# A change to a kernel

A Trainium2 kernel in raw Bass. Each change is traced through the code before it is run; then its result is given, and at the end why.

## The inputs

From the reference program:

~~~python
D_MODEL = 1024
BATCH = 1
SEQ = 512
DEPTH = 2
N_META = 16
BLOCK = 128
WINDOW = 128
RET_HEADS = 8
RET_QK_DIM = D_MODEL // 16
RET_V_DIM = D_MODEL // 8
ATT_Q_HEADS = 8
ATT_KV_HEADS = 2
ATT_GROUP = ATT_Q_HEADS // ATT_KV_HEADS
ATT_HEAD_DIM = D_MODEL // 16
ROPE_DIM = ATT_HEAD_DIM // 4
ROPE_THETA = 500000.0
XPOS_THETA = 10000.0
D_FF = 4 * D_MODEL
EPS = 1e-6
NEG_INF = -1e30
RET_QK = RET_HEADS * RET_QK_DIM
RET_V = RET_HEADS * RET_V_DIM
ATT_Q = ATT_Q_HEADS * ATT_HEAD_DIM
ATT_KV = ATT_KV_HEADS * ATT_HEAD_DIM
SPLITS = (RET_QK, RET_QK, RET_V, RET_V, ATT_Q, ATT_KV, ATT_KV, D_MODEL, D_MODEL)
D_IN = sum(SPLITS)
DEPTH_2 = 1
CHUNK = 64
MEM_LEN = 256
CONV_W = 4
GDN_HEADS = 4
GDN_DK = 128
GDN_DV = 128
GDN_QK = GDN_HEADS * GDN_DK
GDN_VD = GDN_HEADS * GDN_DV
LRU_DIM = D_MODEL // 2
LRU_BLOCKS = 8
LRU_BW = LRU_DIM // LRU_BLOCKS
LRU_C = 8.0
MIX_DIM = GDN_VD + LRU_DIM
IN_SPLITS = (3 * GDN_QK, GDN_VD, GDN_HEADS, GDN_HEADS, LRU_DIM, LRU_DIM)
XA_HEADS = 4
def setup_inputs(seed=0):
    out = dict(first_inputs(seed))
    for name, value in second_inputs(seed + 1).items():
        if name != "x":
            out[name + "_2"] = value
    return out
def setup_inputs(seed=0):
    import zlib
    import numpy as np
    out = dict(_drawn_inputs(seed))
    spreads = {}
    factors = {'attn_sink': 8.0,
     'gdn_norm_w_2': 5.519,
     'lru_conv_b_2': 5.298,
     'lru_ba_2': 8.0,
     'lru_bx_2': 8.0,
     'norm_xattn_w_2': 8.0,
     'norm_mem_w_2': 8.0,
     'norm_ffn_w_2': 10.461}
    for name, (base, spread) in spreads.items():
        noise = np.random.default_rng([zlib.crc32(name.encode()), seed]).standard_normal(out[name].shape)
        drawn = base * np.exp(spread * noise) if base else spread * noise
        out[name] = __import__('jax').numpy.asarray(drawn.astype(out[name].dtype))
    for name, factor in factors.items():
        out[name] = (out[name] * factor).astype(out[name].dtype)
    return out
~~~

## The kernel

This version passes the check below. Parts that the changes do not touch are left out, as marked.

~~~python
import concourse.bass as bass
from concourse import mybir
from contextlib import ExitStack
D, TT, NM = 1024, 528, 16
C_OFF, N = {}, 0
for _n, _w in [("ident", 128), ("ones", 128), ("onesm", 128), ("eps", 1), ("iota", 128),
               ("cosR", 528), ("sinR", 528), ("cosA", 528), ("sinA", 528), ("rel", 928),
               ("mA", 416), ("mB", 272), ("mC", 144), ("sel", 4)]:
    C_OFF[_n] = (N, _w)
    N += _w
C_W = N
C_S = 513
MHW = 8 * 528 + C_S + 112 + 130
STAGE = 28480
ME_OFF = 128 + 4 * 2048
XU_OFF = 3072 + 3 * 512 + 8 * 512 + 4 * 512
# ... lines 17 to 23 left out
LOW = -3.0e38
class Progress:
    def __init__(self, name, sem, known, seen):
        self.name, self.sem, self.n, self.known, self.seen = name, sem, 0, known, seen
    def tick(self, *event):
        self.n += 1
        if event:
            self.mark(*event)
        return 1
    def mark(self, *event):
        self.seen[self.name, event] = self.n
    def at(self, *event):
        return self.known.get((self.name, event), 1)
class Ring:
    def __init__(self, name, bufs, engines, known, seen):
        self.name, self.engines, self.known, self.seen = name, {q.name: q for q in engines}, known, seen
# ... lines 40 to 47 left out
        slot[3] += 1
        self.seen[self.name, event] = (slot[0], slot[1], slot[3])
        return slot[0], back
    def of(self, *event):
        return self.known.get((self.name, event), self.slots[0])[0]
    def number(self, *event):
        return self.known.get((self.name, event), (0, 0, 1))[1]
    def turn(self, *event):
        return self.known.get((self.name, event), (0, 0, 1))[2]
    def give(self, q, *event):
        self.seen.setdefault((self.name, "back", event), []).append((q.name, q.n))
    def drop(self):
        self.i = -1
        return self.slots.pop()
    def add(self, slot):
        self.slots.append(slot)
def program(nc, A, out, known, seen):
    F, U32, FR = mybir.dt.float32, mybir.dt.uint32, mybir.dt.float32r
    ALU, ACT, AX = mybir.AluOpType, mybir.ActivationFunctionType, mybir.AxisListType
    MUL, ADD, SUB, MAX, MIN = ALU.mult, ALU.add, ALU.subtract, ALU.max, ALU.min
    ctx = ExitStack()
    with ctx:
        MH = ctx.enter_context(nc.sbuf_tensor("MH", [128, MHW], F))
        PSM = ctx.enter_context(nc.psum_tensor("PSM", [128, 8, 512], F))
        RAW = ctx.enter_context(nc.sbuf_tensor("RAW", [128, 3 * 1024], F))
        PARTS = ctx.enter_context(nc.sbuf_tensor("PARTS", [128, 4 * 2048], FR))
        with nc.sbuf_tensor("UF", [128, 16 * TT], F) as UF:
            pass
        UX = ctx.enter_context(nc.sbuf_tensor("UX", [128, 16 * TT], FR))
        with nc.sbuf_tensor("CN", [128, C_W - C_S], F) as CN:
            with (nc.sbuf_tensor("QK", [128, 24 * TT], F) as QK,
                  nc.sbuf_tensor("WK", [128, 11696], F) as WK):
                pass
            with (nc.sbuf_tensor("SG", [128, 16 * TT], F) as SG,
                  nc.sbuf_tensor("GOH", [128, 8 * TT], FR) as GOH,
                  nc.sbuf_tensor("GOL", [128, 8 * TT], FR) as GOL,
                  nc.sbuf_tensor("TM", [128, 3248], F) as TM,
                  nc.sbuf_tensor("OA", [128, 8 * TT], FR) as OA):
                pass
            with (nc.sbuf_tensor("HD", [128, 16 * TT], FR) as HD,
                  nc.sbuf_tensor("FY", [128, 8 * TT], F) as FY,
                  nc.sbuf_tensor("FT", [128, 7 * TT], F) as FT):
                pass
            with (nc.sbuf_tensor("HD2", [128, 16 * TT], F),
                  nc.sbuf_tensor("XL", [128, 8 * TT], FR) as XL):
                pass
        with (nc.sbuf_tensor("AB", [128, 128], FR) as AB,
              nc.sbuf_tensor("M", [128, STAGE - 128], F) as M):
            pass
        with nc.sbuf_tensor("LOW", [128, ME_OFF], F):
            with nc.sbuf_tensor("ME", [128, 4096], FR) as ME:
                pass
# ... lines 100 to 105 stand in the diff
            with nc.sbuf_tensor("HO", [128, 8192], FR) as HO:
                pass
        with nc.sbuf_tensor("LOWQ", [128, XU_OFF], F):
            with nc.sbuf_tensor("XU", [128, 8192], FR) as XU:
                pass
        Gd = nc.dram_tensor("gates_dram", (4, 128, 128, 64), F, kind="Internal").ap()
        Ad = nc.dram_tensor("acts_dram", (128, 128, 384), F, kind="Internal").ap()
        def sem(name):
            return ctx.enter_context(nc.semaphore(name))
        T, V, S, G = (Progress(n, sem(n), known, seen) for n in ("pe_done", "dve_done", "act_done", "pool_done"))
        def ring(name, bufs):
            return Ring(name, bufs, (T, V, S, G), known, seen)
        con_in, cn_in, mem_in, ab_in, keys_in, out_done = (
            sem(n) for n in ("con_in", "cn_in", "mem_in", "ab_in", "keys_in", "out_done"))
        h_in = [sem(f"h_in{k}") for k in range(8)]
        con2_in = sem("con2_in")
        ga_in = [sem(f"ga_in{i}") for i in range(4)]
# ... lines 123 to 129 stand in the diff
        def after_all(e, tag):
            for q in (T, V, S, G):
                e.wait_ge(q.sem, q.at("end", tag))
        at = [0]
        def place(n):
            a = at[0]
            at[0] += n
            assert at[0] <= STAGE, at[0]
            return a
        hT = [MH[:, k * TT:k * TT + TT] for k in range(8)]
        oS_ = 8 * TT
        oVec = oS_ + C_S
        oVec2 = oVec + 112
        T2 = 512
        uh_in = [UX[:, k * TT:k * TT + TT] for k in range(8)]
        ul_in = [UX[:, (8 + k) * TT:(8 + k) * TT + TT] for k in range(8)]
        uh = [UX[:, k * T2:k * T2 + T2] for k in range(8)]
        ul = [UX[:, (8 + k) * T2:(8 + k) * T2 + T2] for k in range(8)]
        ux = ((uh_in, ul_in), (uh, ul))
        con = {n: MH[:, oS_ + o:oS_ + o + w] if o < C_S else CN[:, o - C_S:o - C_S + w] for n, (o, w) in C_OFF.items()}
        eps = con["eps"]
        xT = [h[:, 16:] for h in hT]
        def vec(i, k):
            return MH[:, oVec + i * 8 + k:oVec + i * 8 + k + 1]
        def v2(o, n=1):
            return MH[:, oVec2 + o:oVec2 + o + n]
        ps = ring("ps", [0, 2, 4, 6])
        def pv(b, n, rows=128):
            return PSM[0:rows, b:b + 2, 0:264] if n == TT else PSM[0:rows, b, 0:n]
        def quarter(b, n, p):
            return PSM[p:p + 32, b:b + 2, 0:264] if n == TT else PSM[p:p + 32, b, 0:n]
        def fv(ap, n):
            return ap.rearrange("p (a b) -> p a b", a=2) if n == TT else ap
        def segs(n):
            return [(0, 0, 264), (1, 264, 528)] if n == TT else [(0, 0, n)]
        def gemm(e, b, lhs, rhs, n, rows=128):
            for s, lo, hi in segs(n):
                for k in range(len(lhs)):
                    m = e.matmul(PSM[0:rows, b + s, 0:hi - lo], lhs[k], rhs[k][:, lo:hi],
                                 start=(k == 0), stop=(k == len(lhs) - 1))
            return m
        def part(e, b, lhs, rhs, n, k, of):
            for s, lo, hi in segs(n):
                m = e.matmul(PSM[:, b + s, 0:hi - lo], lhs, rhs[:, lo:hi],
                             start=(k == 0), stop=(k == of - 1), skip_group_check=True)
            return m
        order, first = [], {}
        def stream(name, aps):
            first[name] = len(order)
            order.extend(aps)
        for l in range(2):
            w_, ro, ao = A["w_in"], A["w_ret_o"], A["w_att_o"]
# ... lines 182 to 242 left out
        def tile_pe(e, event, i, ws, xs, n, rows=128, ready=None, last=True):
# ... lines 244 to 251 left out
            for k in range(kk):
                if ready:
                    ready(k)
                for s_, lo, hi in segs(n):
                    dst = PSM[0:rows, b + s_, 0:hi - lo]
# ... lines 257 to 291 left out
        def rstd_act(e, tag, n, rs, scale, *done):
            e.preload_act_table(ACT.Ln)
            e.wait_ge(T.sem, T.at(done[0], tag, *done[1:]))
# ... lines 295 to 340 left out
        at[0] = 0
# ... lines 342 to 485 left out
        def in_dve(e, l):
# ... lines 487 to 545 left out
            if l == 0:
                y = sinks[0:64, 0:8].rearrange("p (h a) -> p h a", h=2)
                e.tensor_tensor(y, MH[0:64, oVec + 64:oVec + 72].rearrange("p (h a) -> p h a", h=2),
                                con["sel"][0:64].unsqueeze(1).to_broadcast([64, 2, 4]), MUL).then_inc(V.sem, V.tick())
# ... lines 550 to 552 left out
        def centred_dve(e, l, t):
            c = 256 * (t - 1)
            e.wait_ge(S.sem, S.at("tok", l, t, 3))
            for (r, j0, j1), m in zip(((16, 0, 1), (128, 1, 5)), means[t - 1]):
# ... lines 557 to 561 left out
                e.scalar_tensor_tensor(out=x, in0=y.unsqueeze(3).to_broadcast([r, j1 - j0, 2, 128]),
# ... lines 563 to 593 left out
        def decays_act(e, l, a):
            if a < 4:
# ... lines 596 to 599 left out
                e.activation(PF, con["iota"], ACT.Exp, bias=lgP2[:, 0, a:a + 1], scale=lgP2[:, 0, a:a + 1]).then_inc(
                    S.sem, S.tick())
                e.activation(PB, con["iota"], ACT.Exp, bias=nlB[:, a:a + 1], scale=lgP2[:, 1, a:a + 1]).then_inc(
# ... lines 603 to 757 left out
        def ret_dve(e, l):
            n = TT - 16 * l
            after_all(e, ("in", l))
            def keys_decayed(a):
# ... lines 762 to 765 left out
                def scaled(r, dst, src, dec, m):
                    e.tensor_tensor(dst[0:r].rearrange("p (j two d) -> p j two d", j=m, two=2),
                                    src.rearrange("p (j two d) -> p j two d", j=m, two=2),
                                    dec[0:r, 2 * a:2 * a + 2].unsqueeze(1).unsqueeze(3).to_broadcast([r, m, 2, 64]),
# ... lines 770 to 774 left out
            def decays(a):
# ... lines 776 to 784 left out
                for half in range(2):
                    e.scalar_tensor_tensor(out=sd[half].rearrange("p (j q) -> p j q", j=4),
                                           in0=PSM[:, ps.of("score", l, a) + half, :].rearrange("p (j q) -> p j q", j=4),
                                           scalar=0.125, in1=hs(DT, half).unsqueeze(1).to_broadcast([128, 4, 128]), op0=MUL,
                                           op1=MUL).then_inc(V.sem, V.tick("decay", l, a))
                ps.give(V, "score", l, a)
            def queries_decayed(a):
                def scaled(dst, src, p, m):
                    e.scalar_tensor_tensor(out=dst.rearrange("p (j q) -> p j q", j=m),
                                           in0=src.rearrange("p (j q) -> p j q", j=m), scalar=0.125,
                                           in1=p.unsqueeze(1).to_broadcast([128, m, p.shape[1]]), op0=MUL,
# ... lines 796 to 914 left out
                m.then_inc(T.sem, T.tick("at", l, s))
# ... lines 916 to 954 left out
                e.wait_ge(T.sem, T.at("at", l, s - 3))
# ... lines 956 to 961 left out
        def att_dve(e, l):
            st_ = steps(l)
            for s in range(len(st_) + 3):
                if s < len(st_):
# ... lines 966 to 971 left out
                    e.scalar_tensor_tensor(out=x[:, :, 0:o], in0=PSM[0:nq, b:b + 2, 0:o], scalar=0.125,
                                           in1=mask[0:nq, 0:o].unsqueeze(1).to_broadcast([nq, 2, o]), op0=MUL,
# ... lines 974 to 1000 left out
                    e.wait_ge(T.sem, T.at("at", l, s - 2))
# ... lines 1002 to 1039 left out
                    e.wait_ge(T.sem, T.at("at", l, s - 2))
# ... lines 1041 to 1507 left out
        at[0] = 128
        oq, ok, ov, oz, oxr, ogt = (place(2048) for _ in range(6))
        okt, ovt, owt, ost, oT = place(2048), place(2048), place(2048), place(512), place(10 * 512)
        at[0] = STAGE - 2048 - 416 - C2_W
# ... lines 1512 to 1544 left out
        lev = lambda n: c2["lev"][:, 64 * n:64 * n + 64].unsqueeze(1).to_broadcast([128, 4, 64])
# ... lines 1546 to 1549 left out
        identc = c2["identc"].unsqueeze(1).to_broadcast([128, 4, 64])
# ... lines 1551 to 1792 left out
        def mxp_dve(e):
# ... lines 1794 to 1851 left out
            e.tensor_tensor(c44(tm1), ab[:, :, 0:4], v2(125, 4).unsqueeze(1).to_broadcast([128, 4, 4]), ADD).then_inc(
# ... lines 1853 to 1864 left out
            e.scalar_tensor_tensor(out=c44(g), in0=c44(tm1), scalar=-1.0, in1=ea[:, 0:4].unsqueeze(1).to_broadcast([128, 4, 4]),
# ... lines 1866 to 2109 left out
                m.then_inc(T.sem, T.tick("to", j))
# ... lines 2111 to 2137 left out
        def gdn_dve(e):
# ... lines 2139 to 2143 left out
            def exponents(j):
# ... lines 2145 to 2147 left out
                e.tensor_tensor(hv(X), c2["negL"].unsqueeze(1).to_broadcast([128, 4, 128]), row, SUB).then_inc(
                    V.sem, V.tick("X", j))
                e.tensor_tensor(hv(N1), c2["negU"].unsqueeze(1).to_broadcast([128, 4, 128]), row, ADD).then_inc(
# ... lines 2151 to 2190 left out
                            e.wait_ge(T.sem, T.at("to", j))
# ... lines 2192 to 2248 left out
                e.wait_ge(T.sem, T.at("to", j))
# ... lines 2250 to 2278 left out
        def gdn_pool(e):
            def wide(x):
                return x.unsqueeze(2).to_broadcast([128, 4, 128])
# ... lines 2282 to 2361 left out
        def mxo_pool(e):
            pass
# ... lines 2364 to 2538 left out
                for u in (2 * t, 2 * t + 1):
                    s, y = scr[u % 4], tinyx[u % 4]
                    e.wait_ge(S.sem, S.at("xexp", u))
                    e.reciprocal(y[:, 2:3], y[:, 1:2]).then_inc(V.sem, V.tick())
                    e.wait_ge(V.sem, V.n)
                    e.tensor_scalar(s, s, y[:, 2:3], None, MUL).then_inc(V.sem, V.tick("xprob", u))
            def outs(h):
                for i in range(2):
                    e.wait_ge(S.sem, S.at("hoh", h, i))
                    e.tensor_tensor(ul_of_out(h, i), PSM[:, ps.of("ho", h, i), 0:T2], uh_of_out(h, i).bitcast(F),
                                    SUB).then_inc(V.sem, V.tick("ho", h, i))
                    ps.give(V, "ho", h, i)
            query(0)
            query(1)
            for t in range(6):
                probs(t)
                query(2 + t)
                if t in (2, 4):
                    outs(t // 2 - 1)
            probs(6)
            probs(7)
            outs(2)
            outs(3)
            def rest(o):
                e.wait_ge(S.sem, S.at("xuh", o))
                e.scalar_tensor_tensor(out=xul[o], in0=xT[o], scalar=v2(24 + o), in1=xuh[o].bitcast(F), op0=MUL,
                                       op1=SUB).then_inc(V.sem, V.tick("xul", o))
            for o in range(8):
                W.dve(e, first["xo"] + o + 3)
                e.wait_ge(T.sem, T.at("xo", o))
                e.tensor_tensor(xT[o], PSM[:, ps.of("xo", o), 0:T2], xT[o], ADD).then_inc(V.sem, V.tick("xo", o))
                ps.give(V, "xo", o)
                if o:
                    rest(o - 1)
            e.wait_ge(V.sem, V.at("xo", 7))
            rest(7)
            stage_end(V, "xa")
        def xa_pool(e):
            for o in range(1, 8):
                e.wait_ge(S.sem, S.at("sq", "pq", o))
                if o > 1:
                    e.wait_ge(G.sem, G.at("acc", "pq", o - 1))
                e.tensor_tensor(sqP[0], sqP[0], sqP[o], ADD).then_inc(G.sem, G.tick("acc", "pq", o))
            stage_end(G, "xa")
        acts = [AC[:, i * 1024:i * 1024 + 1024] for i in range(3)]
        qb = lambda o, n: MQ[:, o:o + n]
        at[0] = 0
        oE1, oOn, oY, oGb = place(3 * 512), place(8 * 512), place(4 * 512), place(16384)
        oE2, oGt = oE1 + 512, oE1 + 1024
        chosen_ = [[CH[:, 384 * n + 128 * i:384 * n + 128 * i + 128] for i in range(3)] for n in range(4)]
        sm = qb(place(16), 16)
        TD, FEW, LATE = 384, 128, 20
# ... lines 2591 to 2597 stand in the diff
        E1, E2, Gt = qb(oE1, 512), qb(oE2, 512), qb(oGt, 512)
        uq = [qb(oE1 + i * 512, 512) for i in range(3)]
        onA = [qb(oOn + i * 512, 512) for i in range(4)]
        onB = [qb(oOn + 2048 + i * 512, 512) for i in range(4)]
        oKeys = oOn
        tv, ti = qb(oOn + 2048, 256), qb(oOn + 2304, 256).bitcast(U32)
        gact = [qb(oOn + i * 512, 512) for i in range(4)]
        ggate = [qb(oOn + 2048 + i * 1024, 1024) for i in range(2)]
        gate4 = [x.rearrange("p (f n t) -> p n f t", f=4, n=4) for x in ggate]
        Y = [qb(oY + i * 512, 512) for i in range(4)]
        Gb = [MQ[:, oGb + 8192 * i:oGb + 8192 * i + 8192].rearrange("p (n t) -> p n t", t=64) for i in range(2)]
        kept = MQ[:, oGb:oGb + 16384].rearrange("p (h n t) -> p n h t", h=2, n=128)
        scs = [qb(oGb + i * 2048, 2048) for i in range(4)]
        Qp = [qb(oGb + 8192 + i * 512, 512) for i in range(16)]
        at[0] = oGb + 8192
        PAIRS = 4 * 16 + 12 * 4
        cand, eq, tif = qb(place(8 * PAIRS), 8 * PAIRS), qb(place(2048), 2048), qb(place(256), 256)
        bv, bp, pos_f = qb(place(128), 128), qb(place(128), 128).bitcast(U32), qb(place(512), 512)
        pos_i = qb(place(512), 512).bitcast(U32)
        sqF = [qb(oGb + 9216 + i * 512, 512) for i in range(8)]
        rsF = qb(oGb + 13312, 512)
        b3 = lambda ap: ap.rearrange("p (h k) -> p h k", h=8)
        iota = con["iota"]
        NB = 128
        iP, iU, iD = first["pq"], first["pu"], first["pd"]
        ORDER, END = [3, 0, 1, 2], [15, 34, 53, 72]
        HERE, THERE = 30, FEW - LATE
        FILLS = [(g // 2, 64 * g, 8) for g in range(6)]
        FILL_AT = [74 + 8 * g for g in range(6)]
        def pieces_by(i):
            c = sum(i >= x for x in END)
            if c == 4:
                return 38 * 4
            lo = END[c - 1] if c else 1
            return 38 * c + 38 * (i - lo) / (END[c] - lo)
        def exp_at(i):
            return [n for n, x in zip(ORDER, END) if i == x + 1]
        def share_at(i):
            return [n for n, x in zip(ORDER, END) if i == x + 2]
        def turn_at(i):
            return [n for n, x in zip(ORDER, END) if i == x + 4 and n < 3]
# ... lines 2639 to 2654 stand in the diff
        def late_at(i):
            return [r for r in range(FEW + LATE) if i == late_by(r)]
        def late_gathers_at(i):
            return [r for r in range(FEW + LATE) if i == (0 if r < 7 else late_by(r - 7) + 1)]
        def gates_at(i):
            return [(f, i - FILL_AT[f]) for f, (_, _, eights) in enumerate(FILLS) if 0 <= i - FILL_AT[f] < eights]
        def four_at(f, t8):
            return 2 * (FILL_AT[f] - FILL_AT[0] + t8)
        def last_at(f):
            return FILL_AT[f] + FILLS[f][2] - 1
        def out_sp(i):
            return [(f, c) for f in range(4) for c in range(8) if i == last_at(f) + 5 + 3 * c // 4]
        def out_act(i):
            return [(f, c) for f in range(4) for c in range(8, 16) if i == last_at(f) + 1 + 3 * (c - 8) // 4]
        def half_of(f):
            return f % 2
        def gates_out(f, c):
            return Gd[f, :, 8 * c:8 * c + 8, :], Gb[half_of(f)][:, 8 * c:8 * c + 8, :]
        def peer_sp(e):
            def back(j):
                if j in (0, 112):
                    for s_ in a_out:
                        e.wait_ge(s_, 16 * (28 if j == 0 else 32))
                if j == 0:
                    for out_ in g_out:
                        e.wait_ge(out_, 16 * 32)
                if j >= 4:
                    e.wait_ge(V.sem, V.at("al", j - 4))
                e.dma_start(gact[j % 4][:, 0:TD], Ad[j]).then_inc(ga_in[j % 4], 16)
                if j % 4 == 0:
                    if j >= 8:
                        e.wait_ge(V.sem, V.at("gated", j - 5))
                    e.dma_start(ggate[j // 4 % 2].rearrange("p (f m) -> p f m", f=4),
                                Gd[:, :, j:j + 4, :].rearrange("f p n t -> p f (n t)")).then_inc(gg_in[j // 4 % 2], 16)
            for i in range(NB + 4):
                W.sp(e, iU + i)
                for f, c in out_sp(i):
                    e.wait_ge(S.sem, S.at("gates", f, FILLS[f][2] - 1))
                    e.dma_start(*gates_out(f, c)).then_inc(g_out[half_of(f)], 16)
                if i >= NB:
                    back(i - NB)
            for j in range(4, NB):
                W.sp(e, iD + j)
                back(j)
        def peer_pe(e):
            for o in range(16):
                tile_pe(e, ("pq", o), iP + o, W.both(iP + o), (xuh, xul), T2,
                        ready=(lambda k: e.wait_ge(V.sem, V.at("xul", k))) if o == 0 else None)
                if o == 0:
                    b, back = ps.take("ss", "pq")
                    for q, v in back:
                        e.wait_ge(q.sem, v)
# ... lines 2707 to 2719 left out
            def scores(n):
                for c in range(4):
# ... lines 2722 to 2724 left out
                    if (n, c) == (ORDER[0], 0):
                        e.wait_ge(V.sem, V.at("pq", 15))
                        e.wait_ge(keys_in, 16)
                    for i in range(4):
                        hp = 4 * c + i
                        m = e.matmul(PSM[:, b, 128 * i:128 * i + 128], Qp[hp][:, 128 * n:128 * n + 128],
                                     qb(oKeys + 128 * hp, 128), start=True, stop=True, skip_group_check=True)
                    m.then_inc(T.sem, T.tick("sc", n, c))
            def turn(n):
                b, back = ps.take("e12", n)
# ... lines 2735 to 2739 left out
                m.then_inc(T.sem, T.tick("e12", n))
            def gates(n, t8):
                b, back = ps.take("gates", n, t8)
                for q, v in back:
                    e.wait_ge(q.sem, v)
                for half in range(2):
                    i4 = four_at(n, t8) + half
                    a, o = onA[i4 % 4], onB[i4 % 4]
                    if half:
                        e.wait_ge(S.sem, S.at("onA", i4))
                        e.wait_ge(G.sem, G.at("onB", i4))
                    else:
                        e.wait_ge(V.sem, V.at("onA", i4))
# ... lines 2753 to 2755 left out
                    m.then_inc(T.sem, T.tick("on", i4))
            for i in range(NB):
                up(i)
                if i < 4:
                    scores(ORDER[i])
                for n in turn_at(i):
                    turn(n)
                for n, t8 in gates_at(i):
                    gates(n, t8)
# ... lines 2765 to 2790 left out
            for p in range(4):
                if p < 3:
                    e.wait_ge(G.sem, G.at("pair", p))
                else:
                    e.wait_ge(V.sem, V.at("pair", p))
                part(e, b, con["ones"], sqF[2 * p], T2, p, 4).then_inc(T.sem, T.tick("ss", "f", p))
        def peer_act(e):
            after_all(e, "xa")
            e.dma_start(qb(oKeys, 2048), A["subkeys"]).then_inc(keys_in, 16)
# ... lines 2800 to 2813 left out
            def evict(n, t8):
                b = ps.of("gates", n, t8)
                e.wait_ge(T.sem, T.at("on", four_at(n, t8) + 1))
                if n >= 2:
                    e.wait_ge(g_out[half_of(n)], 256 * (n // 2))
                else:
                    e.wait_ge(V.sem, max(V.at("done", ORDER[3]), V.at("dot", HERE - 1)))
                e.activation(Gb[half_of(n)][:, :, 8 * t8:8 * t8 + 8], PSM[:, b:b + 2, :].rearrange("p a (t n) -> p n (a t)", n=128),
                             ACT.Copy).then_inc(S.sem, S.tick("gates", n, t8))
                ps.give(S, "gates", n, t8)
            def one_hots(n, t8):
                i4 = four_at(n, t8) + 1
                a, t0 = onA[i4 % 4], FILLS[n][1] + 8 * t8 + 4
                if i4 < 4:
                    e.wait_ge(V.sem, V.at("done", ORDER[3]))
                else:
                    e.wait_ge(T.sem, T.at("on", i4 - 4))
                for i in range(4):
                    e.activation(a[:, 128 * i:128 * i + 128], iota, ACT.Abs, bias=E1[:, t0 + i:t0 + i + 1],
                                 scale=-1.0).then_inc(S.sem, S.tick("off", i4))
                e.wait_ge(S.sem, S.at("off", i4))
                e.activation(a, a, ACT.Relu, bias=con["ones"][:, 0:1], scale=-1.0).then_inc(S.sem, S.tick("onA", i4))
# ... lines 2836 to 2840 left out
            for i in range(NB):
# ... lines 2842 to 2852 left out
                if i < 4:
                    n = ORDER[i]
# ... lines 2855 to 2859 left out
                for n in exp_at(i):
                    e.wait_ge(V.sem, V.at("done", n))
                    e.activation(chosen_[n][2], chosen_[n][2], ACT.Exp).then_inc(S.sem, S.tick("gexp", n))
                    e.preload_act_table(ACT.Gelu_apprx_tanh)
                for n in turn_at(i):
                    e.wait_ge(T.sem, T.at("e12", n))
                    dst = MQ[:, oE1:oE1 + 1536].rearrange("p (i t) -> p i t", i=3)[:, :, 128 * n:128 * n + 128]
                    e.activation(dst, PSM[:, ps.of("e12", n), 0:384].rearrange("p (i t) -> p i t", i=3),
                                 ACT.Copy).then_inc(S.sem, S.tick("e12", n))
                    ps.give(S, "e12", n)
                for n, t8 in gates_at(i + 1):
                    one_hots(n, t8)
                for n, t8 in gates_at(i):
                    evict(n, t8)
                for f, c in out_act(i):
                    e.wait_ge(S.sem, S.at("gates", f, FILLS[f][2] - 1))
                    e.dma_start(*gates_out(f, c)).then_inc(g_out[half_of(f)], 16)
            store(NB - 1)
            for i in range(NB):
# ... lines 2879 to 2881 left out
                if i == WHOLE - 1:
                    e.wait_ge(V.sem, V.at("dot", FEW - 1))
# ... lines 2884 to 2888 left out
        def peer_dve(e):
# ... lines 2890 to 2932 left out
            upper = c4[:, :, 0:64].rearrange("p h (i j) -> p h i j", i=4)
            lower = c4[:, :, 64:PAIRS].rearrange("p h (i j) -> p h i j", i=12)
            at4, at2, low4, mid2 = (pos_f[:, 128 * i:128 * i + 128] for i in range(4))
            def choice(n):
                e1, e2, gv = chosen_[n]
                e.wait_ge(S.sem, S.at("sc", n, 3))
                yield from top16(scs[n], 128, 16, tv, ti)
                e.wait_ge(V.sem, V.n)
                if n == ORDER[0]:
                    e.wait_ge(T.sem, T.at("sc", ORDER[3], 3))
                e.tensor_copy(tif, ti).then_inc(V.sem, V.tick())
                for c, i0, n1, n2 in ((upper, 0, 4, 16), (lower, 4, 12, 4)):
                    e.tensor_tensor(c, tvv[:, :, 0, i0:i0 + n1].unsqueeze(3).to_broadcast([128, 8, n1, n2]),
                                    tvv[:, :, 1, 0:n2].unsqueeze(2).to_broadcast([128, 8, n1, n2]), ADD).then_inc(
                                        V.sem, V.tick())
                yield
                yield from top16(cand, PAIRS, 8, bv, bp)
                e.wait_ge(V.sem, V.n)
                e.tensor_tensor(b3(gv), b3(bv), b3(bv)[:, :, 0:1].to_broadcast([128, 8, 16]), SUB).then_inc(V.sem, V.tick())
                for i, (value, op) in enumerate(((4, ALU.logical_shift_right), (2, ALU.logical_shift_right),
                                                 (15, ALU.bitwise_and), (12, ALU.bitwise_and))):
                    e.tensor_scalar(pos_i[:, 128 * i:128 * i + 128], bp, value, None, op).then_inc(V.sem, V.tick())
                e.wait_ge(V.sem, V.n)
                e.tensor_copy(pos_f, pos_i).then_inc(V.sem, V.tick())
                e.wait_ge(V.sem, V.n)
                e.scalar_tensor_tensor(out=at2, in0=at2, scalar=-12.0, in1=at4, op0=ADD, op1=MAX).then_inc(V.sem, V.tick())
                e.scalar_tensor_tensor(out=mid2, in0=at4, scalar=4.0, in1=mid2, op0=ALU.is_ge, op1=MUL).then_inc(
                    V.sem, V.tick())
                e.wait_ge(V.sem, V.n)
                e.tensor_tensor(low4, low4, mid2, SUB).then_inc(V.sem, V.tick())
                yield
                for s_, (pos, dst) in enumerate(((at2, e1), (low4, e2))):
                    e.wait_ge(V.sem, V.n)
                    e.tensor_tensor(q3, pos.unsqueeze(2).to_broadcast([128, 128, 16]),
                                    iota[:, 0:16].unsqueeze(1).to_broadcast([128, 128, 16]), ALU.is_equal).then_inc(
                                        V.sem, V.tick())
                    yield
                    e.wait_ge(V.sem, V.n)
                    e.tensor_tensor(q4, q4, i4_[:, :, s_, :].unsqueeze(2).to_broadcast([128, 8, 16, 16]), MUL).then_inc(
                        V.sem, V.tick())
                    yield
                    e.wait_ge(V.sem, V.n)
                    e.tensor_reduce(dst, q3, AX.X, ADD).then_inc(V.sem, V.tick("done", n))
                    yield
            def share(n):
                gv = chosen_[n][2]
                e.wait_ge(S.sem, S.at("gexp", n))
                e.tensor_reduce(sm[:, 0:8], b3(gv), AX.X, ADD).then_inc(V.sem, V.tick())
                e.wait_ge(V.sem, V.n)
                e.reciprocal(sm[:, 8:16], sm[:, 0:8]).then_inc(V.sem, V.tick())
                e.wait_ge(V.sem, V.n)
                e.tensor_tensor(b3(gv), b3(gv), sm[:, 8:16].unsqueeze(2).to_broadcast([128, 8, 16]), MUL).then_inc(
# ... lines 2985 to 2999 stand in the diff
                e.tensor_copy(few_g, gv).then_inc(V.sem, V.tick("few_g"))
                e.scalar_tensor_tensor(out=e2, in0=e2, scalar=128.0, in1=e1, op0=MUL, op1=ADD).then_inc(V.sem, V.tick())
                e.wait_ge(V.sem, V.n)
                e.tensor_copy(few_i, e2).then_inc(V.sem, V.tick("indices"))
            def dot(s_):
                x, landed, turn_ = rows(s_) if s_ < THERE else late(s_ - THERE)
                e.wait_ge(landed, 16 * turn_)
                if s_ == 0:
                    e.wait_ge(S.sem, S.at("xtm"))
                e.scalar_tensor_tensor(out=x, in0=x, scalar=1.0, in1=xtm, op0=MUL, op1=MUL,
                                       accum_out=few_a[:, s_:s_ + 1]).then_inc(V.sem, V.tick("dot", s_))
            def sum_(s_):
                x, landed, turn_ = late(LATE + s_)
                a = few_a[:, s_:s_ + 1]
                e.wait_ge(landed, 16 * turn_)
                if s_ == 0:
                    e.wait_ge(V.sem, V.at("few"))
                    e.tensor_scalar(few_y, x, a, None, MUL).then_inc(V.sem, V.tick("sum", s_))
                else:
                    e.wait_ge(V.sem, V.at("sum", s_ - 1))
                    e.scalar_tensor_tensor(out=few_y, in0=x, scalar=a, in1=few_y, op0=MUL, op1=ADD).then_inc(
                        V.sem, V.tick("sum", s_))
            pieces = (n for n in ORDER for _ in choice(n))
# ... lines 3023 to 3041 stand in the diff
                if i == 0:
                    e.wait_ge(S.sem, S.at("gates", 5, 7))
                e.tensor_tensor(y, y, kept[:, i], MUL).then_inc(V.sem, V.tick())
                e.wait_ge(gg_in[i // 4 % 2], 16 * (i // 8 + 1))
                e.tensor_tensor(x, x, gate4[i // 4 % 2][:, i % 4], MUL).then_inc(V.sem, V.tick("gated", i))
            def rest(i):
                e.wait_ge(S.sem, S.at("ah", i))
                e.tensor_tensor(acts[i % 3][:, 512:512 + TD], gact[i % 4][:, 0:TD], acts[i % 3][:, 0:TD].bitcast(F),
                                SUB).then_inc(V.sem, V.tick("al", i))
            gated(0)
            gated(1)
            rest(0)
            for i in range(NB):
                W.dve(e, iD + i + 2)
                if i + 2 < NB:
                    gated(i + 2)
                if i + 1 < NB:
                    rest(i + 1)
                if i == WHOLE:
                    e.wait_ge(S.sem, S.at("few"))
                    e.tensor_tensor(few_a, few_a, few_g, MUL).then_inc(V.sem, V.tick("few"))
                for r in late_at(i):
                    if r < LATE:
                        dot(THERE + r)
                    else:
                        sum_(r - LATE)
            for d in range(8):
                e.wait_ge(T.sem, T.at("pd", NB - 1, d))
                e.tensor_tensor(xT[d], PSM[:, ps.of("pd", d // 2) + d % 2, 0:T2], xT[d], ADD).then_inc(V.sem, V.tick("acc", d))
                if d % 2:
                    ps.give(V, "pd", d // 2)
            e.wait_ge(S.sem, S.at("sq", "f", 7))
            e.tensor_tensor(sqF[6], sqF[6], sqF[7], ADD).then_inc(V.sem, V.tick("pair", 3))
            scaled_dve(e, "f", xT, xT, lambda k: v2(32 + k), rsF, T2)
        def result(e, k):
            e.wait_ge(V.sem, V.at("scaled", "f", k))
            e.dma_start(out[128 * k:128 * k + 128, :], xT[k]).then_inc(out_done, 16)
        def peer_pool(e):
            def gather(to, table, s_, landed):
                e.indirect_dma_start(to, None, table, bass.IndirectOffsetOnAxis(ap=few_i[:, s_:s_ + 1], axis=0)).then_inc(
# ... lines 3082 to 3096 stand in the diff
            for i in range(NB):
                if iU + i + 3 in W.pooled:
                    for s_ in dots_at(i):
                        e.wait_ge(V.sem, V.at("dot", s_))
                    W.pool(e, iU + i + 3)
# ... lines 3102 to 3115 stand in the diff
                    W.pool(e, iD + i + 2)
                for r in late_gathers_at(i):
                    if r == 0:
                        e.wait_ge(T.sem, T.at("pu", NB - 1))
                    if r >= LATE + 7:
                        e.wait_ge(V.sem, V.at("sum", r - LATE - 7))
                    elif r >= 7:
                        e.wait_ge(V.sem, V.at("dot", THERE + r - 7))
                    to, landed, _ = late(r)
                    if r < LATE:
                        gather(to, A["peer_rows"], THERE + r, landed)
                    else:
                        gather(to, A["peer_v"].rearrange("n p d -> (n p) d"), r - LATE, landed)
            for p in range(3):
                e.wait_ge(S.sem, S.at("sq", "f", 2 * p + 1))
                e.tensor_tensor(sqF[2 * p], sqF[2 * p], sqF[2 * p + 1], ADD).then_inc(G.sem, G.tick("pair", p))
        with nc.Block() as block:
            @block.tensor
            def tensor(e):
                for l in range(2):
                    in_pe(e, l)
                    ret_pe(e, l)
                    att_pe(e, l)
                    mix_pe(e, l)
                    ff_pe(e, l)
                mxp_pe(e)
                gdn_pe(e)
                mxo_pe(e)
                xa_pe(e)
                peer_pe(e)
            @block.vector
            def vector(e):
                for l in range(2):
                    in_dve(e, l)
                    ret_dve(e, l)
                    att_dve(e, l)
                    mix_dve(e, l)
                    ff_dve(e, l)
                mxp_dve(e)
                gdn_dve(e)
                mxo_dve(e)
                xa_dve(e)
                peer_dve(e)
            @block.scalar
            def scalar(e):
                e.dma_start(MH[:, oS_:oS_ + C_S], A["consts"][:, 0:C_S]).then_inc(con_in, 16)
                e.dma_start(MH[:, oVec:oVec + 112], A["vec1"]).then_inc(con_in, 16)
                for l in range(2):
                    in_act(e, l)
                    ret_act(e, l)
                    att_act(e, l)
                    mix_act(e, l)
# ... lines 3168 to 3204 left out
def constants():
# ... lines 3206 to 3240 left out
    put("iota", np.broadcast_to(p[None, :], (128, 128)).astype(f))
# ... lines 3242 to 3246 left out
    def put(n, a, at=0):
# ... lines 3248 to 3258 left out
def kernel(**inputs):
# ... lines 3260 to 3263 left out
    I = {k: np.asarray(v) for k, v in inputs.items()}
# ... lines 3265 to 3276 left out
    pair = np.concatenate([np.arange(64) + 64 * x for a in range(4) for x in (a, a + 4)])
    apart = np.concatenate([np.arange(0, 8), np.arange(16, 40), np.arange(8, 16), np.arange(40, 64)])
    spread = lambda c: c.reshape(-1, 64)[:, apart].reshape(-1)
    rot = np.concatenate([np.arange(q0, v0), spread(a0 + pair), spread(np.arange(k0, va0)), np.arange(va0, r0)])
# ... lines 3281 to 3283 left out
    arr["w_att_o"] = np.stack([chunks(I["w_att_o"][l][pair], 4, 256) for l in range(2)])
# ... lines 3285 to 3325 left out
        before, known = known, {}
# ... lines 3327 to 3331 left out
~~~

## The check

Each version is built for the chip and then run in the instruction-level simulator with its race detector on. The run must end, and the outputs must be finite and agree with the reference within bounds. A version can fail by a data race, a semaphore race, a deadlock, NaN or inf, wrong values, a read of memory that it has not written, or a refusal by the build. The simulator fills memory that was never written with NaN and refuses most reads of bytes that still belong to an earlier tile.

## Change 1, to the kernel above

~~~diff
--- before.py
+++ after.py
@@ -100,6 +100,8 @@
         with (nc.sbuf_tensor("AC", [128, 3 * 1024], FR) as AC,
               nc.sbuf_tensor("MQ", [128, STAGE - 3072], F) as MQ):
             pass
+        with nc.sbuf_tensor("AF", [128, 3 * 1024], F) as AF:
+            pass
         with nc.sbuf_tensor("CH", [128, 3 * 1024], F) as CH:
             pass
         with nc.sbuf_tensor("LOWH", [128, HO_OFF], F):
@@ -123,7 +125,7 @@
         a_out = [sem(f"a_out{i}") for i in range(4)]
         g_out = [sem(f"g_out{i}") for i in range(2)]
         gg_in = [sem(f"gg_in{i}") for i in range(2)]
-        gu_in = [sem(f"gu_in{i}") for i in range(8)]
+        gu_in = [sem(f"gu_in{i}") for i in range(11)]
         gv_in = [sem(f"gv_in{i}") for i in range(8)]
         def stage_end(q, tag):
             q.mark("end", tag)
@@ -2591,7 +2593,7 @@
         xtm = qb(place(1024), 1024)
         few_a, few_g, few_i = qb(oE1 + TD, 128), qb(oGt + TD, 128), qb(oE2 + TD, 128).bitcast(U32)
         gu = [qb(oOn, 1024), qb(oOn + 1024, 1024)] + [qb(oGb + 13312 + 1024 * i, 1024) for i in range(3)]
-        gu2 = [CH[:, 1024 * i:1024 * i + 1024] for i in range(3)]
+        gu2 = [AF[:, 1024 * i:1024 * i + 1024] for i in range(3)] + [CH[:, 1024 * i:1024 * i + 1024] for i in range(3)]
         gv_ = [UF[:, 1024 * i:1024 * i + 1024] for i in range(7)]
         few_y = UF[:, 7168:8192]
         assert at[0] <= STAGE - 3072
@@ -2639,16 +2641,20 @@
         def dots_at(i):
             return [s_ for s_ in range(THERE) if i == dot_at(s_)]
         def dot_at(s_):
-            return 21 + 50 * s_ // (HERE - 1) if s_ < HERE else 80 + 46 * (s_ - HERE) // (THERE - 1 - HERE)
+            return 21 + 50 * s_ // (HERE - 1) if s_ < HERE else 78 + 48 * (s_ - HERE) // (THERE - 1 - HERE)
         def rows(s_):
             if s_ < HERE:
                 return gu[s_ % 5], gu_in[s_ % 5], s_ // 5 + 1
-            return gu2[s_ % 3], gu_in[5 + s_ % 3], (s_ - HERE) // 3 + 1
+            r = s_ - HERE
+            return gu2[r % 6], gu_in[5 + r % 6], r // 6 + 1
         def late(r):
             return gv_[r % 7], gv_in[r % 7], r // 7 + 1
         def gathers_at(i):
-            return [s_ for s_ in range(THERE) if i == (
-                (18 if s_ < 5 else dot_at(s_ - 5) + 1) if s_ < HERE else (77 if s_ < HERE + 3 else dot_at(s_ - 3) + 1))]
+            def when(s_):
+                if s_ < HERE:
+                    return 18 if s_ < 5 else dot_at(s_ - 5) + 1
+                return dot_at(s_ - 6) + 1 if s_ >= HERE + 6 else (75 if s_ < HERE + 3 else 77)
+            return [s_ for s_ in range(THERE) if i == when(s_)]
         def late_by(r):
             return 6 + 116 * r // (FEW + LATE - 1)
         WHOLE = late_by(LATE)
@@ -2985,15 +2991,16 @@
                     V.sem, V.tick("chosen", n))
             def one_hots(n, t8):
                 i4 = four_at(n, t8)
-                a, o, t0 = onA[i4 % 4], onB[i4 % 4], FILLS[n][1] + 8 * t8
+                a, t0 = onA[i4 % 4], FILLS[n][1] + 8 * t8
+                pair = qb(oOn + 2048 + 512 * (i4 % 4), 1024)
                 if i4 >= 4:
-                    e.wait_ge(T.sem, T.at("on", i4 - 4))
+                    e.wait_ge(T.sem, T.at("on", i4 - 3))
+                e.tensor_tensor(pair.rearrange("p (t n) -> p t n", t=8), iota.unsqueeze(1).to_broadcast([128, 8, 128]),
+                                E2[:, t0:t0 + 8].unsqueeze(2).to_broadcast([128, 8, 128]), ALU.is_equal).then_inc(
+                                    V.sem, V.tick("onB", i4))
                 for i in range(4):
                     e.tensor_scalar(a[:, 128 * i:128 * i + 128], iota, E1[:, t0 + i:t0 + i + 1], Gt[:, t0 + i:t0 + i + 1],
                                     ALU.is_equal, MUL).then_inc(V.sem, V.tick("onA", i4))
-                e.tensor_tensor(o.rearrange("p (t n) -> p t n", t=4), iota.unsqueeze(1).to_broadcast([128, 4, 128]),
-                                E2[:, t0:t0 + 4].unsqueeze(2).to_broadcast([128, 4, 128]), ALU.is_equal).then_inc(
-                                    V.sem, V.tick("onA", i4))
             def indices():
                 e1, e2, gv = chosen_[3]
                 e.wait_ge(V.sem, V.at("chosen", 3))
@@ -3023,19 +3030,23 @@
             made = 0
             for i in range(NB):
                 W.dve(e, iU + i + 2)
-                for s_ in dots_at(i):
-                    dot(s_)
+                if i < FILL_AT[0]:
+                    for s_ in dots_at(i):
+                        dot(s_)
                 while i >= 1 and made < pieces_by(i) and next(pieces, None) is not None:
                     made += 1
                 for n in share_at(i):
                     share(n)
                 if i == 17:
                     indices()
-                for n, t8 in gates_at(i):
+                for n, t8 in gates_at(i + 1):
                     if t8 == 0:
                         e.wait_ge(S.sem, S.at("e12", FILLS[n][0]))
                         e.wait_ge(V.sem, V.at("done", ORDER[3]))
                     one_hots(n, t8)
+                if i >= FILL_AT[0]:
+                    for s_ in dots_at(i):
+                        dot(s_)
             def gated(i):
                 e.wait_ge(ga_in[i % 4], 16 * (i // 4 + 1))
                 x, y = (gact[i % 4][:, 256 * h:256 * h + 256 - 128 * h].rearrange("p (f t) -> p f t", t=64) for h in range(2))
@@ -3082,15 +3093,11 @@
                     landed, 16)
             def one_hots(n, t8):
                 i4 = four_at(n, t8) + 1
-                o, t0 = onB[i4 % 4], FILLS[n][1] + 8 * t8 + 4
-                e.wait_ge(S.sem, S.at("e12", FILLS[n][0]))
-                if i4 < 4:
-                    e.wait_ge(V.sem, V.at("done", ORDER[3]))
-                else:
-                    e.wait_ge(T.sem, T.at("on", i4 - 4))
-                for i in range(4):
-                    e.tensor_scalar(o[:, 128 * i:128 * i + 128], iota, E2[:, t0 + i:t0 + i + 1], Gt[:, t0 + i:t0 + i + 1],
-                                    ALU.is_equal, MUL).then_inc(G.sem, G.tick("onB", i4))
+                t0 = FILLS[n][1] + 8 * t8 + 4
+                o = onB[i4 % 4].rearrange("p (t n) -> p t n", t=4)
+                e.wait_ge(V.sem, V.at("onB", i4 - 1))
+                e.tensor_tensor(o, o, Gt[:, t0:t0 + 4].unsqueeze(2).to_broadcast([128, 4, 128]), MUL).then_inc(
+                    G.sem, G.tick("onB", i4))
             for i in range(3):
                 if iU + i in W.pooled:
                     W.pool(e, iU + i)
@@ -3102,14 +3109,14 @@
                 for s_ in gathers_at(i):
                     if s_ == 0:
                         e.wait_ge(V.sem, V.at("indices"))
-                    if s_ == HERE:
+                    if s_ == HERE + 3:
                         e.wait_ge(S.sem, S.at("e12", ORDER[3]))
-                    if s_ >= HERE + 3:
-                        e.wait_ge(V.sem, V.at("dot", s_ - 3))
+                    if s_ >= HERE + 6:
+                        e.wait_ge(V.sem, V.at("dot", s_ - 6))
                     elif 5 <= s_ < HERE:
                         e.wait_ge(V.sem, V.at("dot", s_ - 5))
                     gather(rows(s_)[0], A["peer_rows"], s_, rows(s_)[1])
-                for n, t8 in gates_at(i):
+                for n, t8 in gates_at(i + 1):
                     one_hots(n, t8)
             for i in range(NB):
                 if iD + i + 2 in W.pooled:
~~~

### Trace

1. The hunks in order.
 - A new SBUF tensor `AF` [128, 3*1024] fp32 is opened and closed between the `AC`/`MQ` block and the `CH` block.
 - `gu_in` grows from 8 to 11 semaphores.
 - `gu2` becomes six buffers: three in `AF`, then three in `CH`.
 - `dot_at` for s_ >= 30 becomes 78 + 48*(s_-30)//77.
 - `rows` rotates by 6 over `gu2` and `gu_in[5..10]`; `gathers_at` issues 30..32 at i=75, 33..35 at i=77, later ones after `dot_at(s_ - 6)`.
 - DVE `one_hots` writes 8 columns of `onB` (a pair of slots) first, then `onA`, and waits `"on", i4 - 3`.
 - The DVE loop makes one-hots one step ahead, and from i=74 dots follow them.
 - Pool `one_hots` multiplies `onB` in place by `Gt`.
 - Pool's `e12` wait moves from gather 30 to gather 33; the dot wait goes from distance 3 to distance 6. Pool one-hots also move one step ahead.

2. Semaphores. The largest index is `gu_in[5 + 5]` = 10, inside 11. For s_=30, r=0: slot 0, count 16. For s_=36: slot 0, count 32, after the wait on dot 30. For s_=107: r=77, slot 5, turn 13, count 208; slot 5 is served by r=5,11,...,77, 13 gathers. Each slot has at most one gather in flight, because gather s_ waits on dot s_-6. The counts close.

3. DVE one-hots. At i=73, `gates_at(74)` gives (0,0), i4=0; `pair` = oOn+2048..3072, `onB[0]` and `onB[1]`. At i=74, i4=2: `pair` = oOn+3072..4096, slots 2 and 3. At i=75, i4=4: slots 0 and 1 again, last read by PE for on 0 and on 1; `T.at("on", 1)` covers both, as PE completes matmuls in order. `onA[0]` was read by on 0, also covered. i4 is always even, so the pair never wraps past slot 3. The operands are SBUF fp32 with 8x128 shapes, starting at partition 0. This closes.

4. Does the first write at i=73 land on live bytes? `onA[0..1]` lies in `gu[0]` and `onB` lies over `tv`, `ti`. `dot_at(29)` = 71, and the last `done` comes no earlier than i=72 for ORDER[3]. The line `e.wait_ge(V.sem, V.at("done", ORDER[3]))` at t8 == 0 therefore follows both. `E2` for block 0 is covered by `S.at("e12", 0)`, issued at i=38. Closed.

5. Pool one-hots. `e.wait_ge(V.sem, V.at("onB", i4 - 1))` orders the in-place multiply after the DVE write. That DVE write itself followed PE's last read of both slots. `Gt` became ready through the same DVE chain (`e12` waited on by DVE before `onB`). PE waits `G.at("onB", i4)` for the odd half and `V.at("onA", i4)` for the even half, whose `onA` tick comes after `onB`. The even half takes `Gt` from `onA` and the odd half takes it from `onB`, once each. Closed.

6. Can the new order block? At i, DVE waits PE on 2*(i+1-74)-3, which belongs to gates of step i-1. PE at i-1 needs Pool's one-hots queued at Pool step i-2. Pool at i=79 waits dot 30, which DVE issues at i=78 after its one-hots; those need only PE step 77. Pool gather 33 at i=77 waits `e12` of block 2, from PE's turn at 72+4=76, which needs no Pool product beyond step 75. No cycle shows in printed lines.

7. Where do `AF` and `CH` lie? `with (... "AC" ..., ... "MQ" ...): pass` releases both. `with nc.sbuf_tensor("AF", ...) as AF: pass` then allocates at the same level and releases. `with nc.sbuf_tensor("CH", ...) as CH: pass` follows with nothing live added between. The file relies on reuse of the released base: `UF` over `UX`, and `LOW` opened only to push `ME` up. So `AF`, `CH` and `AC` all begin at the same byte after `UX`, and `AF` and `CH` have equal size, 12288 bytes per partition. Hence `gu2[0]` is `gu2[3]`, `gu2[1]` is `gu2[4]`, and `gu2[2]` is `gu2[5]`. The six buffers are three.

8. Is `chosen_` hit? `chosen_[n]` takes `CH[:, 384 * n ...]`, so block 2 sits in words 768..1151, across `gu2[0]` and `gu2[1]`. Gather 30 writes words 0..1023 at Pool i=75. `share_at` gives block 2 at i=74 on DVE, and `turn_at` gives it at i=76 on PE, which produces `e12` from the chosen values. The wait `S.at("e12", ORDER[3])` now stands only at `s_ == HERE + 3`, so gather 30 has none. Pool's latest DVE wait before it is `onB` for gates 75, which does not require PE's turn at 76. Although the turn's operand lines are left out, `share` itself multiplies `b3(gv)`, in these bytes, and the removed wait was what protected them.

9. Independently of the turn, do gather 30 and gather 33 order? Gather 33 at i=77 writes `CH[:, 0:1024]`, the bytes of `AF[:, 0:1024]`. Its only wait is `e12` of block 2, because the dot wait begins at `s_ >= HERE + 6`. Dot 30 is issued at `dot_at(30)` = 78 and reads and writes those bytes after `gu_in[5]` reaches 16. Nothing orders gather 33 with gather 30's writes, nor with dot 30: dot 30 waits only `gu_in[5]`, gather 33 signals `gu_in[8]`. The Trainium skill's "DMA: Bandwidth & Descriptors" says that two DMAs through the same engine are not ordered, and that only the completion semaphore orders them. The same holds for pairs 31/34 and 32/35, and then for gather 36 against dot 33: gather 36 waits dot 30 only, while `dot_at(33)` = 79.

10. Could ordering arise by another path? Pool's one-hots before i=77 wait on DVE `onB` for gates up to 77, issued by DVE at i=76, before dot 30 at i=78. `e12` is an ACT tick from PE data. Neither observes `gu_in[5]` nor dot 30. The suspicion stands.

11. Weighing. The one-hot rewrite, counters and rotation hold. The aliasing of `AF` with `CH` leaves a gather over `chosen_` without its `e12` wait, and then gathers 33..35 over rows that gathers 30..32 and dots 30..32 still own. Wrong dot products would follow too, but the missing order exists on every schedule and is seen at the access itself. The forecast is an unordered access in SBUF, most likely around gather 30 against the readers of block 2's chosen values, or else gather 33 against gather 30 or dot 30.

Verdict before the run: it fails with a data race (chance of passing: 6 in 100).

### Result

The version failed with a data race.

~~~text
RaceCondition: Single-core race (core 0)
READ(CH) without proper synchronization with prior op WRITE(AF) that updates gu_in5 to 16, but this READ only waited on gu_in5 >= 0. The prior op is SDMA packets on SWDGE queue 0 (qPoolDynamic) engines 0,1,2,3,4,5,6,7,8,9,10,11,12,13,14,15 (#30 on engine 0).
Prior Instruction I-36375 :  PL DMACopy out=[dt.float32@AF_set:[[3072, 128], [1, 1024]]] in=[dt.float32@peer_rows_dram_set:[[1024, 16384], [1, 1024]], dt.uint32@MQ_set+926:[[25408, 128], [1, 1]], R[Pool_last_index_36373]] queue=qPoolDynamic mode=Copy oob_is_err=True cce_op=AluOpType.bypass single_packet=False ant_dge_precooked=False  update:S[gu_in5]+=16
Current Instruction I-17995 :  PE Matmult wait:S[dve_done]>=2497 out=[dt.float32@PSM_set+1024:[[4096, 128], [1, 128]]] in=[dt.float32@MH_set+4224:[[4979, 128], [1, 128]], dt.float32@CH_set+768:[[3072, 128], [1, 128]]] start_tensor_calc=True stop_tensor_calc=True is_transpose=True tile_size=(128, 128) tile_position=(0, 0) 
~~~

## Trying a fix

Steps 7 and 8: `AF` shares `CH`'s base. Column 926-896=30 of `few_i` and `gu_in5` name gather 30; the PE transpose reads `CH` at 768, `chosen_[2]`. With the printed stage full, the repair needs three rows, distance 3, the early `e12` wait and matching `dot_at`.

~~~diff
--- before.py
+++ after.py
@@ -101,6 +101,4 @@
               nc.sbuf_tensor("MQ", [128, STAGE - 3072], F) as MQ):
             pass
-        with nc.sbuf_tensor("AF", [128, 3 * 1024], F) as AF:
-            pass
         with nc.sbuf_tensor("CH", [128, 3 * 1024], F) as CH:
             pass
@@ -126,5 +124,5 @@
         g_out = [sem(f"g_out{i}") for i in range(2)]
         gg_in = [sem(f"gg_in{i}") for i in range(2)]
-        gu_in = [sem(f"gu_in{i}") for i in range(11)]
+        gu_in = [sem(f"gu_in{i}") for i in range(8)]
         gv_in = [sem(f"gv_in{i}") for i in range(8)]
         def stage_end(q, tag):
@@ -2594,5 +2592,5 @@
         few_a, few_g, few_i = qb(oE1 + TD, 128), qb(oGt + TD, 128), qb(oE2 + TD, 128).bitcast(U32)
         gu = [qb(oOn, 1024), qb(oOn + 1024, 1024)] + [qb(oGb + 13312 + 1024 * i, 1024) for i in range(3)]
-        gu2 = [AF[:, 1024 * i:1024 * i + 1024] for i in range(3)] + [CH[:, 1024 * i:1024 * i + 1024] for i in range(3)]
+        gu2 = [CH[:, 1024 * i:1024 * i + 1024] for i in range(3)]
         gv_ = [UF[:, 1024 * i:1024 * i + 1024] for i in range(7)]
         few_y = UF[:, 7168:8192]
@@ -2642,10 +2640,10 @@
             return [s_ for s_ in range(THERE) if i == dot_at(s_)]
         def dot_at(s_):
-            return 21 + 50 * s_ // (HERE - 1) if s_ < HERE else 78 + 48 * (s_ - HERE) // (THERE - 1 - HERE)
+            return 21 + 50 * s_ // (HERE - 1) if s_ < HERE else 80 + 46 * (s_ - HERE) // (THERE - 1 - HERE)
         def rows(s_):
             if s_ < HERE:
                 return gu[s_ % 5], gu_in[s_ % 5], s_ // 5 + 1
             r = s_ - HERE
-            return gu2[r % 6], gu_in[5 + r % 6], r // 6 + 1
+            return gu2[r % 3], gu_in[5 + r % 3], r // 3 + 1
         def late(r):
             return gv_[r % 7], gv_in[r % 7], r // 7 + 1
@@ -2654,5 +2652,5 @@
                 if s_ < HERE:
                     return 18 if s_ < 5 else dot_at(s_ - 5) + 1
-                return dot_at(s_ - 6) + 1 if s_ >= HERE + 6 else (75 if s_ < HERE + 3 else 77)
+                return dot_at(s_ - 3) + 1 if s_ >= HERE + 3 else 77
             return [s_ for s_ in range(THERE) if i == when(s_)]
         def late_by(r):
@@ -3110,8 +3108,8 @@
                     if s_ == 0:
                         e.wait_ge(V.sem, V.at("indices"))
-                    if s_ == HERE + 3:
+                    if s_ == HERE:
                         e.wait_ge(S.sem, S.at("e12", ORDER[3]))
-                    if s_ >= HERE + 6:
-                        e.wait_ge(V.sem, V.at("dot", s_ - 6))
+                    if s_ >= HERE + 3:
+                        e.wait_ge(V.sem, V.at("dot", s_ - 3))
                     elif 5 <= s_ < HERE:
                         e.wait_ge(V.sem, V.at("dot", s_ - 5))
~~~

Gather 30 now follows the `e12` wait, and every later gather follows the last dot on its own row; slot 0 ends at r=75, count 416. The paired one-hots and their step of lookahead stay. The older `dot_at` is restored. The remaining risk is that the one-hots, never reached by the check, hide a second fault in their order against left-out lines. Chance of passing: 85 in 100.

The patched version passed the check.

The pass confirms the mended order of gathers and dots, not the chip, where it was not run. The patch cures the fault but gives up the six rows; the paired one-hots stay. "stage full" is false: 304 words remain, under one row. That the repair "needs three rows" is not shown: whether three more rows fit elsewhere was not tried. "never reached by the check" is false: PE's gates at i=74 and 75 precede the failing turn. "every later gather" holds from 33. The restored `dot_at` was not tested alone.

## Why change 1 failed

Writes to rows laid over bytes still in use must be ordered after every earlier access to those bytes, directly or through another access. Before the change, `S.at("e12", ORDER[3])` at `s_ == HERE` held gather 30 until ACT had copied out PE's turn.

A chip would be harmed: the gather may land before PE reads, replacing block 2's chosen indices with table data. The DMA page of the Trainium skill makes the completion semaphore the proof that data has landed. PE's read does not wait on it, and such a wait would not help, since PE would then read the table data: the gather has to come after the read.

The trace in hindsight. The forecast was right. Steps 7 and 8 decided it: shared bytes and the missing `e12` wait on gather 30.

Step 8 is false in "`share` itself multiplies `b3(gv)`, in these bytes, and the removed wait was what protected them". Block 2's `gv` is words 1024..1151, in gather 31's row, outside gather 30's 0..1023. DVE also runs `share(2)` at i=74 before the `onB` that Pool awaits, so `share` was already ordered. The unprotected reader is PE's turn.

Step 9's "gather 36 waits dot 30 only" skips the conditional `dots_at(i)` wait, which at i=79 would cover dots 32 and 33; `W.pooled` is left out. Gather 33 against gather 30 and dot 30 stands in the code but is not in the message; the patched version lacks it.

The message settles the aliasing and the turn's operand, which step 8 left open.

To carry over. When a ring of buffers is extended with a tensor opened after an earlier one was released, compute both base addresses, then list every read and write of the shared words. If a wait moves to a later gather, check each earlier gather against the reader that the wait protected, and look for another wait that already orders the two.
